# A change to a kernel

A Trainium2 kernel in raw Bass. Each change is traced through the code before it is run; then its result is given, and at the end why.

## The inputs

From the reference program:

~~~python
D_MODEL = 1024
BATCH = 1
SEQ = 512
DEPTH = 1
GRID_W = 64
CTX_LEN = 256
D_MIX = D_MODEL
D_REC = D_MIX // 2
D_ATT = D_MIX - D_REC
HEAD_DIM = 64
N_ATT_HEADS = D_ATT // HEAD_DIM
N_REC_BLOCKS = 8
REC_BLOCK = D_REC // N_REC_BLOCKS
CONV_W = 4
CONV_PAD_LEFT = 2
LRU_C = 8.0
WIN_ROWS = 8
WIN_COLS = 16
D_FF = 2816
N_MOD = 9
RES_W_FFN = 0.5
EPS = 1e-6
NEG_INF = -1e30
C_RG = D_REC
C_Q = 2 * D_REC
C_K = C_Q + D_ATT
C_V = C_K + D_ATT
D_IN = C_V + D_ATT
kernel_name = "hybrid_rglru_natten_macaron_dit_layer"
_drawn_inputs = setup_inputs
def setup_inputs(seed: int = 0) -> dict:
    key = jax.random.key(seed)
    ks = jax.random.split(key, 24)
    nrm = jax.random.normal
    f32 = jnp.float32
    lam_u = jax.random.uniform(ks[20], (DEPTH, 2, D_REC), f32, 0.9, 0.999)
    a0 = lam_u ** (1.0 / LRU_C)
    return {
        "x": nrm(ks[0], (BATCH, SEQ, D_MODEL), f32),
        "c": nrm(ks[1], (BATCH, D_MODEL), f32),
        "ctx": nrm(ks[2], (BATCH, CTX_LEN, D_MODEL), f32),
        "c_ctx": nrm(ks[3], (D_MODEL,), f32),
        "w_mod": nrm(ks[4], (DEPTH, D_MODEL, N_MOD * D_MODEL), f32) * D_MODEL ** -0.5,
        "b_mod": nrm(ks[5], (DEPTH, N_MOD * D_MODEL), f32) * 0.02,
        "norm_pre": 1.0 + 0.05 * nrm(ks[6], (DEPTH, 3, D_MODEL), f32),
        "norm_post": 1.0 + 0.05 * nrm(ks[7], (DEPTH, 3, D_MODEL), f32),
        "ffn1_w_gu": nrm(ks[8], (DEPTH, D_MODEL, 2 * D_FF), f32) * D_MODEL ** -0.5,
        "ffn1_w_down": nrm(ks[9], (DEPTH, D_FF, D_MODEL), f32) * D_FF ** -0.5,
        "ffn2_w_gu": nrm(ks[10], (DEPTH, D_MODEL, 2 * D_FF), f32) * D_MODEL ** -0.5,
        "ffn2_w_down": nrm(ks[11], (DEPTH, D_FF, D_MODEL), f32) * D_FF ** -0.5,
        "w_in": nrm(ks[12], (DEPTH, D_MODEL, D_IN), f32) * D_MODEL ** -0.5,
        "w_out": nrm(ks[13], (DEPTH, D_MIX, D_MODEL), f32) * D_MIX ** -0.5,
        "conv_w": nrm(ks[14], (DEPTH, CONV_W, D_REC), f32) * CONV_W ** -0.5,
        "conv_b": nrm(ks[15], (DEPTH, D_REC), f32) * 0.02,
        "lru_wa": nrm(ks[16], (DEPTH, 2, N_REC_BLOCKS, REC_BLOCK, REC_BLOCK), f32) * REC_BLOCK ** -0.5,
        "lru_ba": nrm(ks[17], (DEPTH, 2, D_REC), f32) * 0.02,
        "lru_wx": nrm(ks[18], (DEPTH, 2, N_REC_BLOCKS, REC_BLOCK, REC_BLOCK), f32) * REC_BLOCK ** -0.5,
        "lru_bx": nrm(ks[19], (DEPTH, 2, D_REC), f32) * 0.02,
        "lru_lambda": jnp.log(a0) - jnp.log1p(-a0),
        "na_rpb": nrm(ks[21], (DEPTH, N_ATT_HEADS, 2 * WIN_ROWS - 1, 2 * WIN_COLS - 1), f32) * 0.1,
    }
def setup_inputs(seed=0):
    import zlib
    import numpy as np
    out = dict(_drawn_inputs(seed))
    spreads = {}
    factors = {'conv_b': 3.67, 'lru_ba': 49.223, 'lru_bx': 8.0, 'na_rpb': 50.909}
    for name, (base, spread) in spreads.items():
        noise = np.random.default_rng([zlib.crc32(name.encode()), seed]).standard_normal(out[name].shape)
        drawn = base * np.exp(spread * noise) if base else spread * noise
        out[name] = __import__('jax').numpy.asarray(drawn.astype(out[name].dtype))
    for name, factor in factors.items():
        out[name] = (out[name] * factor).astype(out[name].dtype)
    return out
~~~

## The kernel

This version passes the check below. Parts that the changes do not touch are left out, as marked.

~~~python
from contextlib import ExitStack
import concourse.bass as bass
from concourse import mybir
F32 = mybir.dt.float32
F32R = mybir.dt.float32r
ALU = mybir.AluOpType
ACT = mybir.ActivationFunctionType
AX_X = mybir.AxisListType.X
P = 128
D = 1024
KC = D // P
HALF_D = D // 2
LAT, CTX = 512, 256
# ... lines 14 to 17 left out
FC = FF // P
PAIRS = FC // 2 - 1
# ... lines 20 to 25 left out
KCOLS = 32
# ... lines 27 to 39 left out
R_C, R_CC, R_BMOD, R_PRE, N_R1 = 0, 8, 16, 88, 112
# ... lines 41 to 46 left out
N_XKVQ, N_IN, N_OUT = 16, 20, 8
T_OUT = N_IN
N_MIX = T_OUT + N_OUT
MOD_GROUPS = 8
MOD_CHUNKS = 7 * KC // MOD_GROUPS
MOD_COLS = MOD_CHUNKS * P
GROUPS = [0, 3, 4, 2, 1]
# ... lines 54 to 69 left out
def known(v):
    return isinstance(v, int)
def build(nc, x, c, ctx_in, c_ctx, w_mod, b_mod, norm_pre, norm_post, w_gu1, w_dn1, w_gu2, w_dn2,
# ... lines 73 to 80 left out
    rpb_rows = nc.dram_tensor("rpb_rows", (ROWS, NH, ROWS, GRID_W), F32, kind="Internal").ap()
    rpb_full = nc.dram_tensor("rpb_full", (3, P, NH, LOCK), F32, kind="Internal").ap()
    with ExitStack() as ctx:
# ... lines 84 to 91 left out
        M_O = W_O + 3 * SLOTS * 4 * D
# ... lines 93 to 109 left out
        MRAW = at("MRAW", M_O + 18432, [P, 2, 2, MOD_COLS])
        MACC = at("MACC", M_O + 32768, [P, 2, MOD_COLS])
        MH = at("MH", M_O + 39936, [P, 2, MOD_COLS], F32R)
        ML = at("ML", M_O + 47104, [P, 2, MOD_COLS], F32R)
# ... lines 114 to 125 left out
        V = at("V", M_O + 42176, [P, HPAIRS, TOK])
# ... lines 127 to 133 left out
        def v_hi(j, cols):
            return HH[:, j, cols] if j < 8 else HL[:, j - 8, cols]
        def v_lo(j, cols):
            if j >= 8:
                return VCL[:, j - 8, cols]
            o = LAT * (j % 2)
            return (WH, WL)[j // 4][:, 4 + (j % 4) // 2, o + cols.start:o + cols.stop]
# ... lines 141 to 166 left out
        def small(name, shape, dt=F32):
# ... lines 168 to 172 left out
            assert base + so[0] <= 229344
            return t
        IDENT = small("IDENT", [P, P])
        MOD = small("MOD", [P, 72, 2])
        C1 = small("C1", [P, N_R1])
        C2 = small("C2", [P, N_R2])
        CS = small("CS", [P, KC, 2])
# ... lines 180 to 190 left out
        PS = ctx.enter_context(nc.psum_tensor("PS", [P, 8, 512], F32))
# ... lines 192 to 197 left out
        mod_in = [sem(f"mod_in{i}") for i in range(2)]
# ... lines 199 to 204 left out
        mrow_act, mrow_dve, mod01_turned, mod01_made, a_made, mod_own, mod_hi, mod_lo, mod_red, mod_made = (
            sem(n) for n in ("mrow_act", "mrow_dve", "mod01_turned", "mod01_made", "a_made", "mod_own", "mod_hi",
                             "mod_lo", "mod_red", "mod_made"))
# ... lines 208 to 213 left out
        y_ready, y_added, diag_made, grow_ps, grow_made, ysum, yg_pool, yg_dve, resid, onesr_set = (sem(n) for n in (
            "y_ready", "y_added", "diag_made", "grow_ps", "grow_made", "ysum", "yg_pool", "yg_dve", "resid",
            "onesr_set"))
# ... lines 217 to 224 left out
        PRE_T, POST_T = [NTT, NTT, NLT], [NTT, NLT, NLT]
# ... lines 226 to 233 left out
        def ffn_counts(n):
            ntok = TOK if n == 0 else LAT
            return ntok, 2 * ntok // P, n * (FC // 2), n * (PAIRS + 1) * 2 * NTT
        def added_before(n):
            return n * PAIRS * 2 * NTT
# ... lines 239 to 249 left out
        def _(sp):
            def load(s, u, src):
                if not known(u) or u > RAW[s]:
# ... lines 253 to 256 left out
                if len(src.shape) == 3:
                    dst = dst.rearrange("p (k n) -> p k n", n=src.shape[2])
                sp.dma_start(dst, src).then_inc(landed[s], 16)
            def ds(off, n):
                return slice(off, off + n) if known(off) else bass.ds(off, n)
            def at_cols(w, off, n):
                return col_range(w)[:, :, off:off + n] if known(off) else col_range(w)[:, :, bass.ds(off, n)]
            def mix_load(t):
                s, u = mix_use(t)
                if t < T_OUT:
                    src = at_cols(w_in, GROUPS[t // 4] * 512 + (t % 4) * P, P)
                else:
                    src = row_blocks(w_out)[t - T_OUT]
                load(s, u, src)
            def ffn_loads(n, w_gu, w_dn, uses, B, A, Dn):
                def up(slots, use, chunk):
                    for g in range(2):
                        load(slots[g], uses[slots[g]] + use, at_cols(w_gu, chunk * P + g * FF, P))
                def down(use, first):
                    for j in range(2):
                        r = first + j
                        src = row_blocks(w_dn)[r] if known(r) else \
                            row_blocks(w_dn)[bass.ds(r, 1)].rearrange("a p n -> p (a n)")
                        load(Dn[j], uses[Dn[j]] + use, src)
                def mod_load(i, q):
                    src = at_cols(w_mod, i * MOD_COLS + 2 * D, MOD_COLS)[:, 2 * q:2 * q + 2, :]
                    sp.dma_start(MRAW[:, q % 2, :, :], src).then_inc(mod_in[q % 2], 16)
# ... lines 284 to 291 left out
                def pair(i, last, mod=False, next_mod=False):
                    if not last:
                        up(B, i + 2, i * 2 + 4)
                    elif n == 0:
                        mix_load(0)
                        mix_load(1)
                    down(i + 1, i * 2 + 2)
                    if not last:
                        up(A, i + 2, i * 2 + 5)
                    elif n == 0:
                        mix_load(2)
                        mix_load(3)
                    if mod:
                        for q in (2, 3):
                            sp.wait_ge(mod_own, i * 16 + 4 * q - 4)
                            mod_load(i, q)
                        if next_mod:
                            for q in (0, 1):
                                sp.wait_ge(mod_own, i * 16 + 4 * q + 12)
                                mod_load(i + 1, q)
                    if mod:
                        spread_bias(i)
                first = MOD_GROUPS if n == 0 else 0
                if n == 0:
                    with sp.Fori(0, MOD_GROUPS - 1, 1) as i:
                        pair(i, False, True, True)
                    pair(MOD_GROUPS - 1, False, True)
                with sp.Fori(first, PAIRS - 1, 1) as i:
                    pair(i, False)
                pair(PAIRS - 1, True)
            def spread_bias(i):
                sp.wait_ge(rpb_put, 16 * ROWS)
                for v, first in ((0, 31), (1, 23), (2, 15)):
                    for e in range(QCOLS // MOD_GROUPS):
                        src = rpb_rows[:, :, :, ds(i * -2 + first - e, KCOLS)].rearrange("q h r x -> q (h r) x")
                        dst = rpb_full[v, ds(i * 16 + 8 * e, 8)].rearrange("q h (r x) -> q (h r) x", x=KCOLS)
                        sp.dma_start(dst, src).then_inc(rpb_spread, 16)
            sp.dma_start(R1[R_C:R_C + KC, :], c.rearrange("l (r p) -> (l r) p", p=P)).then_inc(c_in, 16)
            sp.dma_start(R1[R_CC:R_CC + KC, :], c_ctx.rearrange("(r p) -> r p", p=P)).then_inc(c_in, 16)
            for n in range(NM01):
                load(M01[n], M01[:n].count(M01[n]), row_blocks(w_mod)[n // 2][:, (n % 2) * D:(n % 2 + 1) * D])
            ffn_loads(0, w_gu1, w_dn1, U_FFN1, B1, A1, D1)
            sp.wait_ge(mod_red, MOD_GROUPS)
            for t in range(NTT):
                if t >= 2:
                    sp.wait_ge(resid, t - 1)
                sp.dma_start(XST[:, t % 2, :], x_t[t] if t < NLT else ctx_t[t - NLT]).then_inc(xst_in[t % 2], 16)
                if t == 1:
                    mix_load(4)
                    mix_load(5)
            sp.wait_ge(gw_zeroed, 1)
            for g, w in ((0, lru_wa), (1, lru_wx)):
                src = w.rearrange("l d (c two) i j -> (l two) i (d c) j", two=2)
# ... lines 345 to 358 stand in the diff
            sp.dma_start(BIASM, rpb_full[1].rearrange("p (a h) n -> p a (h n)", h=2)).then_inc(biasm_in, 16)
            sp.wait_ge(pv, NU // 2)
            for t in range(T_OUT + 2, N_MIX):
                mix_load(t)
            ffn_loads(1, w_gu2, w_dn2, U_FFN2, B2, A2, D2)
            for t in range(NLT):
                sp.wait_ge(resid, POST_N[2] + t + 1)
                sp.dma_start(out_t[t], YX[:, t, :]).then_inc(stored, 16)
            sp.wait_ge(stored, 16 * NLT)
        @block.scalar
        def _(act):
            def make_hi(s, u):
                act.wait_ge(landed[s], u * 16 + 16)
                if not (known(u) and u == 0):
                    act.wait_ge(used[s], u)
                nc.scalar.activation(WH[:, s, :], WR[:, s, :], ACT.Copy).then_inc(hi_made[s], 1)
            squares = []
            def square(src, junk, col, done):
                if squares:
                    act.wait_ge(squares[-1], squares.count(squares[-1]))
                squares.append(done)
                nc.scalar.activation(junk, src, ACT.Square, scale=D ** -0.5, accum_out=SS[:, col:col + 1]).then_inc(done, 1)
            def h_full(n):
                for k in range(KC):
# ... lines 383 to 388 left out
                        if PRE_T[n] == NTT:
                            act.wait_ge(h_lo_c, n * KC + k - 3)
                    m = 24 * n + k
                    ins = nc.scalar.activation(h32(n, k)[:, 0:LAT], PS[:, b, 0:LAT], ACT.Identity,
                                               bias=MOD[:, m, 0:1], scale=APRE[:, k, 0:1])
                    if PRE_T[n] == NTT:
                        ins = nc.scalar.activation(h32(n, k)[:, LAT:TOK], PS[:, b + 1, 0:CTX], ACT.Identity,
                                                   bias=MOD[:, m, 1:2], scale=APRE[:, k, 1:2])
                    ins.then_inc(h_32, 1)
            def ffn(n, uses, B, A, Dn):
                ntok, nj, cb, yb = ffn_counts(n)
                nh = len(token_halves(ntok))
                def silu(r, cnt, bank):
                    g = (A, B)[r][0]
                    act.wait_ge(used[g], cnt + uses[g] - cb)
                    if not (known(cnt) and cnt == 1):
                        act.wait_ge(a_lo[r], cnt - 1)
                    nc.scalar.activation(SG[:, r, 0:ntok].rearrange("p (h w) -> p h w", h=nh),
                                         PS[:, bank:bank + nh, 0:ntok // nh], ACT.Silu).then_inc(silu_made[r], 1)
                def high(r, cnt):
                    act.wait_ge(au_made[r], cnt)
                    nc.scalar.activation(AH[:, r, 0:ntok], SG[:, r, 0:ntok], ACT.Copy).then_inc(a_hi[r], 1)
                def tiles(slots, use):
# ... lines 412 to 426 stand in the diff
                    high(0, i + cb + 2)
                silu(1, cb + 1, 0)
                tiles(B, 1)
                tiles(Dn, 0)
                high(1, cb + 1)
                silu(0, cb + 1, 4)
                tiles(A, 1)
                high(0, cb + 1)
                if n == 0:
                    with act.Fori(0, MOD_GROUPS, 1) as i:
                        pair(i, True, True)
                with act.Fori(MOD_GROUPS if n == 0 else 0, PAIRS if n == 0 else PAIRS - 1, 1) as i:
                    pair(i, True)
                if n == 1:
                    pair(PAIRS - 1, False)
            def grow_out(n, dsts):
                act.wait_ge(grow_ps, n + 1)
                for dst, bank in dsts:
                    ins = nc.scalar.activation(dst.rearrange("p (a n) -> p a n", a=2), PS[:, bank:bank + 2, :], ACT.Copy)
                ins.then_inc(grow_made, 1)
            def post_squares(n):
                for t in range(POST_T[n] + (n < 2)):
                    if t < POST_T[n]:
                        if n == 1:
                            act.wait_ge(wo_done, t + 1)
                            src = PS[:, 2 * t:2 * t + 2, :].rearrange("p a n -> p (a n)")
                        else:
                            act.wait_ge(ysum, t + 1 + (NTT if n == 2 else 0))
                            src = y_acc(n // 2, t)
                        square(src, JUNK5[:, :] if n == 1 else JUNK[:, :], POST_C[n] + t, sq_post)
# ... lines 457 to 459 left out
            def load_rows(dst, r, n, src):
                act.dma_start(dst[r:r + n, :], src).then_inc(rows_in, 16)
# ... lines 462 to 468 left out
            nc.scalar.activation(CS[:, :, :].rearrange("p k a -> p a k"), PS[:, 3, 0:16].rearrange("p (a k) -> p a k", a=2),
                                 ACT.Silu).then_inc(cs_made, 1)
            load_rows(R1, R_BMOD, 72, rows128(b_mod))
# ... lines 472 to 475 left out
            for t in range(NTT):
                if t + 2 < NTT:
                    load_x(t + 2)
                r0, cnt, src = small_rows[t]
                load_rows(R2, r0, cnt, rows128(src))
# ... lines 481 to 483 left out
            nc.scalar.activation(MROW[0:2, 0:D].rearrange("p (a n) -> p a n", a=2), PS[0:2, 4:6, :],
                                 ACT.Copy).then_inc(mrow_act, 1)
# ... lines 486 to 490 left out
            nc.scalar.activation(ONESR[:, :], ONES[:, 0:2], ACT.Copy).then_inc(onesr_set, 1)
# ... lines 492 to 522 left out
            for n in range(N_IN):
                while t_hi <= n + 6 and t_hi < T_OUT + 2:
# ... lines 525 to 534 left out
            for j in range(10):
                act.wait_ge(vt, j + 1)
                nc.scalar.activation(v_hi(j, slice(0, LAT)), PS[:, j % 4, :], ACT.Copy).then_inc(vt_hi, 1)
            for j in range(RC):
                act.wait_ge(yr_f, j + 1)
                nc.scalar.activation(YRH[j], XR[:, j, 2:2 + LAT], ACT.Copy).then_inc(yr_hi, 1)
# ... lines 541 to 548 left out
            def probabilities(u):
# ... lines 550 to 552 left out
                nc.scalar.activation(PR[:, u % 2, :], PR[:, u % 2, :], ACT.Copy, scale=RDEN[:, c0:c0 + 1]).then_inc(p_made, 1)
            def transposed_hi(u):
# ... lines 555 to 557 left out
                nc.scalar.activation(PTH[:, u % 4, :], PS[:, 2 + u % 2, :], ACT.Copy).then_inc(pt_hi, 1)
            def output_hi(p):
                act.wait_ge(pv, NBLK * (p + 1))
                act.wait_ge(yr_lo, RC)
                for h in range(2):
                    ph = slice(DH * h, DH * h + DH)
                    ins = nc.scalar.activation(by_tokens(YAH, ph, p), heads_out(4 + 2 * (p % 2), ph, h), ACT.Copy)
# ... lines 565 to 577 left out
            for t in range(T_OUT + 2, N_MIX):
# ... lines 579 to 587 left out
        def _(pool):
# ... lines 589 to 593 left out
            def make_lo(s, u):
                pool.wait_ge(hi_made[s], u - RAW[s] + 1)
                nc.gpsimd.tensor_tensor(WL[:, s, :], WR[:, s, :], WH[:, s, :].bitcast(F32),
                                        ALU.subtract).then_inc(lo_made[s], 1)
            def rstd(col, t, ready, cnt, done):
                pool.wait_ge(ready, cnt)
                after_own(nc.gpsimd.tensor_scalar(MS[:, t:t + 1], SS[:, col:col + 1], EPS, None, ALU.add))
                nc.gpsimd.tensor_tensor(RS[:, col:col + 1], MS[:, t:t + 1], MHALF[:, :], ALU.pow).then_inc(done, 1)
            def diagonal_pre(n, t):
                rstd(PRE_C[n] + t, t, sq_pre, PRE_N[n] + t + 1, rstd_pre)
                pool.wait_ge(rstd_pre, PRE_N[n] + t + 1)
                r = RS[:, PRE_C[n] + t:PRE_C[n] + t + 1].broadcast_to([P, P])
                nc.gpsimd.tensor_tensor(dg(n)[:, t, :], IDENT[:, :], r, ALU.mult).then_inc(dg_made, 1)
            def h_low(n):
                for k in range(KC):
                    pool.wait_ge(h_hi, n * KC + k + 1)
                    nc.gpsimd.tensor_tensor(HL[:, k, LAT:TOK], h32(n, k)[:, LAT:TOK], HH[:, k, LAT:TOK].bitcast(F32),
                                            ALU.subtract).then_inc(h_lo_c, 1)
            def ffn(n, uses, B, A, Dn):
                def tiles(slots, use):
                    for s in slots:
                        make_lo(s, uses[s] + use)
# ... lines 616 to 618 left out
                with pool.Fori(0, PAIRS if n == 0 else PAIRS - 1, 1) as i:
# ... lines 620 to 622 left out
                if n == 1:
                    tiles(Dn, PAIRS)
            def post(n):
                for t in range(POST_T[n] + 1):
                    if n != 1 and t < POST_T[n] and t % 2 == 0:
# ... lines 628 to 632 left out
                        nc.gpsimd.tensor_tensor(YG[:, 0, :], y_acc(n // 2, t), GROW[:, 0 if t < NLT else 1, :],
                                                ALU.mult).then_inc(yg_pool, 1)
# ... lines 635 to 667 left out
            for t in range(6, T_OUT - 1):
# ... lines 669 to 682 left out
            def mask_bias(v, b):
                view = b.rearrange("p a (r x) -> p a r x", x=KCOLS)
                m = MASK[:, v, :].unsqueeze(1).unsqueeze(1).broadcast_to([P, view.shape[1], view.shape[2], KCOLS])
                nc.gpsimd.tensor_tensor(view, view, m, ALU.add).then_inc(bias_made, 1)
# ... lines 687 to 689 left out
            make_lo(*mix_use(T_OUT - 1))
            def heads(p):
# ... lines 692 to 694 left out
                else:
                    for s in ((4, 5), (0, 1))[e]:
                        pool.wait_ge(lo_made[s], mix_use((17, T_OUT - 1)[e])[1] - RAW[s] + 1)
# ... lines 698 to 700 left out
                nc.gpsimd.tensor_tensor(QL[e][:, :], Q[:, p, :], QH[e][:, :].bitcast(F32), ALU.subtract)
                nc.gpsimd.tensor_tensor(KL[e][:, :], K[:, p, :], KH[e][:, :].bitcast(F32), ALU.subtract).then_inc(qk_made, 1)
            pool.wait_ge(proj_out, N_XKVQ)
            heads(0)
            for t in range(T_OUT, T_OUT + 2):
# ... lines 706 to 709 left out
            for j in range(RC):
                pool.wait_ge(yr_hi, j + 1)
                nc.gpsimd.tensor_tensor(YRL[j], XR[:, j, 2:2 + LAT], YRH[j].bitcast(F32), ALU.subtract).then_inc(yr_lo, 1)
# ... lines 713 to 717 left out
            for t in range(T_OUT + 2, N_MIX):
# ... lines 719 to 728 left out
        def _(pe):
            def turn(n, chunks):
                last = PRE_T[n] - 1
# ... lines 732 to 739 left out
                for k in early:
# ... lines 741 to 744 left out
                    part(k, range(last - 1))
                for k in early:
                    part(k, [last - 1])
                for k in chunks:
                    if k >= 4:
                        pe.wait_ge(h_32, n * KC + k - 3)
                    part(k, [last] if k in early else range(last + 1)).then_inc(turned, 1)
            def project(s, halves, banks, wait_k=None):
                ins = None
                for k in range(KC):
                    if wait_k is not None:
                        pe.wait_ge(h_lo, wait_k + k + 1)
                        if wait_k < 2 * KC:
                            pe.wait_ge(h_lo_c, wait_k + k + 1)
                    wh, wl = WH[:, s, k * P:k * P + P], WL[:, s, k * P:k * P + P]
                    for w, h, first, last in ((wh, HH, True, False), (wh, HL, False, False), (wl, HH, False, True)):
                        for (j, sl, n), bank in zip(halves, banks):
                            ins = nc.tensor.matmul(PS[:, bank, 0:n], w, h[:, k, sl], start=(k == 0 and first),
                                                   stop=(k == KC - 1 and last))
                return ins
            def three(out_ps, lh, ll, rh, rl, first, last):
                nc.tensor.matmul(out_ps, lh, rh, start=first, stop=False)
                nc.tensor.matmul(out_ps, lh, rl, start=False, stop=False)
                return nc.tensor.matmul(out_ps, ll, rh, start=False, stop=last)
            def ffn(n, uses, B, A, Dn):
                ntok, nj, cb, yb = ffn_counts(n)
                ab = added_before(n)
                halves = token_halves(ntok)
                def up(r, use, bank, wait_k=None):
# ... lines 774 to 784 stand in the diff
                    pe.nop().then_inc(used[Dn[1]], 1)
                def down_unit(j, use, bank):
                    t, half = j // 2, j % 2
                    tk = slice(t * P, t * P + P)
                    col = slice(half * HALF_D, half * HALF_D + HALF_D)
                    for q, r in ((0, 1), (1, 0)):
                        s = Dn[q]
                        ins = three(PS[:, bank, :], AH[:, r, tk], AL[:, r, tk], WH[:, s, col], WL[:, s, col],
                                    q == 0, q == 1)
                        if j == nj - 1:
                            if q == 0:
                                ins.then_inc(used[s], 1)
                    return ins
                pe.wait_ge(h_32, n * 2 * KC + KC)
                up(1, 0, 0, wait_k=2 * n * KC)
                up(0, 0, 4)
                if n == 0:
                    pe.wait_ge(onesr_set, 1)
                def pair(i, mod):
                    pe.wait_ge(au_made[1], i + cb + 1)
                    up(1, i + 1, 0)
                    for q in range(2):
                        pe.wait_ge(lo_made[Dn[q]], i + uses[Dn[q]] - RAW[Dn[q]] + 1)
# ... lines 808 to 814 stand in the diff
                                nc.tensor.matmul(PS[:, 7, c0:c0 + 2], MH[:, r, m * P:m * P + P], ONESR[:, :],
                                                 start=True, stop=False)
                                ins = nc.tensor.matmul(PS[:, 7, c0:c0 + 2], ML[:, r, m * P:m * P + P], ONESR[:, :],
                                                       start=False, stop=True)
# ... lines 819 to 825 stand in the diff
                        if mod and j == 0:
                            reduce_mod()
# ... lines 828 to 836 stand in the diff
                for q in range(2):
                    pe.wait_ge(lo_made[Dn[q]], uses[Dn[q]] - RAW[Dn[q]] + PAIRS + 1)
                for r in range(2):
                    pe.wait_ge(a_lo[r], cb + PAIRS + 1)
                for j in range(nj):
                    if j >= 4 and j % 2 == 0:
                        pe.wait_ge(ysum, n * NTT + j // 2 - 1)
                    down_unit(j, PAIRS, 4 + j % 4).then_inc(y_ready, 1)
                release_down(yb + nj * (PAIRS + 1))
            def grow(n, streams, bank, ones, diag, ones_count):
                pe.wait_ge(ones_set, ones_count)
                pe.wait_ge(diag_made, n + 1)
                for g in range(streams):
                    for k in range(KC):
                        b = bank + 2 * g + k // 4
                        ins = nc.tensor.matmul(PS[:, b, (k % 4) * P:(k % 4) * P + P], ones[:, :],
                                               diag[:, g, k, :], start=True, stop=True)
                ins.then_inc(grow_ps, 1)
            pe.wait_ge(ident_set, 1)
            pe.wait_ge(c_in, 32)
            nc.tensor.transpose(PS[:, 3, 0:2 * KC], R1[0:2 * KC, :], IDENT[0:2 * KC, 0:2 * KC]).then_inc(c_turned, 1)
            pe.wait_ge(cs_made, 1)
            for n in range(NM01):
                s = M01[n]
                pe.wait_ge(landed[s], 16 * M01[:n].count(s) + 16)
                for half in range(2):
                    ins = nc.tensor.matmul(PS[0:2, 4 + 2 * (n % 2) + half, :], CS[:, n // 2, :],
# ... lines 864 to 909 left out
            for j in range(10):
                if j >= 4:
                    pe.wait_ge(vt_lo, j - 3)
                for t in range(HPAIRS):
                    if j < 8:
                        k0 = ROWS * KSTART[j // 2] + P * (j % 2)
                        src = V[:, t, k0:k0 + P]
                    else:
                        src = V[:, t, LAT + (j - 8) * P:LAT + (j - 7) * P]
                    ins = nc.tensor.transpose(PS[:, j % 4, t * P:t * P + P], src, IDENT[:, :])
# ... lines 920 to 968 left out
            for k in range(4):
                s, u = mix_use(T_OUT + k)
# ... lines 971 to 981 left out
            for t in range(NLT):
                tk = slice(t * P, t * P + P)
                for half in range(2):
                    col = slice(half * HALF_D, half * HALF_D + HALF_D)
                    for k in range(4):
                        s, u = mix_use(T_OUT + 4 + k)
# ... lines 988 to 993 left out
            for k in range(4):
                pe.nop().then_inc(used[mix_use(T_OUT + 4 + k)[0]], 1)
# ... lines 996 to 998 left out
        def _(dve):
# ... lines 1000 to 1004 left out
            def a_columns(n):
                g = C1[:, R_PRE + KC * n:R_PRE + KC * n + KC].unsqueeze(2).broadcast_to([P, KC, 2])
                nc.vector.scalar_tensor_tensor(out=APRE[:, :, :], in0=MOD[:, 24 * n + 8:24 * n + 16, :], scalar=1.0,
                                               in1=g, op0=ALU.add, op1=ALU.mult).then_inc(a_made, 1)
            def diagonal(n, streams, diag, res_w):
                g = C2[:, R_POST + KC * n:R_POST + KC * n + KC].unsqueeze(2).broadcast_to([P, KC, 2])
                after_own(nc.vector.scalar_tensor_tensor(out=GCOL[:, :, :], in0=MOD[:, 24 * n + 16:24 * n + 24, :],
                                                         scalar=res_w, in1=g, op0=ALU.mult, op1=ALU.mult))
                for r in range(streams):
                    for k in range(KC):
                        ins = nc.vector.tensor_scalar(diag[:, r, k, :], IDENT[:, :], GCOL[:, k, r:r + 1], None, ALU.mult)
                ins.then_inc(diag_made, 1)
            def h_high(n):
                w = TOK if PRE_T[n] == NTT else LAT
                for k in range(KC + 1):
                    if k < KC:
                        dve.wait_ge(h_32, n * KC + k + 1)
                        nc.vector.tensor_copy(HH[:, k, 0:w], h32(n, k)[:, 0:w]).then_inc(h_hi, 1)
                    if k:
                        q = k - 1
                        dve.wait_ge(h_hi, n * KC + q + 1)
                        nc.vector.tensor_tensor(HL[:, q, 0:LAT], h32(n, q)[:, 0:LAT], HH[:, q, 0:LAT].bitcast(F32),
                                                ALU.subtract).then_inc(h_lo, 1)
            def ffn(n, uses, B, A):
                ntok, nj, cb, yb = ffn_counts(n)
                nh = len(token_halves(ntok))
                def times_u(r, cnt, bank):
                    dve.wait_ge(silu_made[r], cnt)
                    g = (A, B)[r][1]
                    dve.wait_ge(used[g], cnt + uses[g] - cb)
                    s = SG[:, r, 0:ntok].rearrange("p (h w) -> p h w", h=nh)
                    nc.vector.tensor_tensor(s, s, PS[:, bank:bank + nh, 0:ntok // nh], ALU.mult).then_inc(au_made[r], 1)
                    dve.wait_ge(a_hi[r], cnt)
                    nc.vector.tensor_tensor(AL[:, r, 0:ntok], SG[:, r, 0:ntok], AH[:, r, 0:ntok].bitcast(F32),
                                            ALU.subtract).then_inc(a_lo[r], 1)
# ... lines 1040 to 1085 stand in the diff
                def rest(q):
                    dve.wait_ge(rstd_post, POST_N[n] + q + 1)
                    c0 = POST_C[n] + q
                    if n == 1:
                        yg = YX[:, NLT + q % 2, :]
                        dve.wait_ge(yg_dve, yg_b + q + 1)
                    else:
                        yg = YG[:, q % 2, :]
                        if q % 2 == 0:
                            dve.wait_ge(yg_pool, yg_pb + q // 2 + 1)
                        else:
                            dve.wait_ge(yg_dve, yg_b + q // 2 + 1)
                    x0 = YX[:, q, :]
                    if n == 0:
                        dve.wait_ge(xst_in[q % 2], 16 * (q // 2 + 1))
                        x0 = XST[:, q % 2, :]
                    nc.vector.scalar_tensor_tensor(out=YX[:, q, :], in0=yg, scalar=RS[:, c0:c0 + 1], in1=x0, op0=ALU.mult,
                                                   op1=ALU.add).then_inc(resid, 1)
                yg_b, yg_pb = (0, NTT // 2, NTT // 2 + NLT)[n], (0, 0, NTT // 2)[n]
                for t in range(tiles):
                    if n == 1:
                        if t == 0:
                            dve.wait_ge(grow5_made, 1)
# ... lines 1109 to 1111 left out
                        nc.vector.tensor_tensor(YX[:, NLT + t % 2, :], PS[:, 2 * t:2 * t + 2, :].rearrange("p a n -> p (a n)"),
                                                GROW5[:, :], ALU.mult).then_inc(yg_dve, 1)
# ... lines 1114 to 1119 left out
                    nc.vector.tensor_tensor(y2, y2, PS[:, b:b + 2, :], ALU.add).then_inc(ysum, 1)
                    if t % 2 == 1:
# ... lines 1122 to 1126 left out
                        nc.vector.tensor_tensor(YG[:, 1, :], y, GROW[:, 0 if t < NLT else 1, :], ALU.mult).then_inc(yg_dve, 1)
# ... lines 1128 to 1134 left out
            nc.vector.tensor_copy(C1[:, :], PS[:, 2, 0:N_R1]).then_inc(c1_made, 1)
# ... lines 1136 to 1138 left out
            nc.vector.tensor_tensor(MOD[:, 0:2 * KC, :], PS[:, 4, 0:4 * KC].rearrange("p (m a) -> p m a", a=2),
                                    C1[:, R_BMOD:R_BMOD + 2 * KC].unsqueeze(2).broadcast_to([P, 2 * KC, 2]),
                                    ALU.add).then_inc(mod01_made, 1)
# ... lines 1142 to 1147 left out
            after_own(nc.vector.tensor_scalar(neg, lam, -1.0, None, ALU.mult))
            nc.vector.tensor_tensor(neg, neg, lam, ALU.max).then_inc(lam_abs, 1)
            dve.wait_ge(lam_exp, 1)
            after_own(nc.vector.tensor_scalar(s2, e, 2.0, None, ALU.add))
            after_own(nc.vector.reciprocal(s1, s2))
            after_own(nc.vector.tensor_tensor(s1, s1, e, ALU.mult))
            after_own(nc.vector.tensor_tensor(s2, s1, s1, ALU.mult))
            after_own(nc.vector.tensor_scalar(acc, s2, 1.0 / 19, None, ALU.mult))
            for d in (17, 15, 13, 11, 9, 7, 5, 3):
                after_own(nc.vector.scalar_tensor_tensor(out=acc, in0=acc, scalar=1.0 / d, in1=s2, op0=ALU.add, op1=ALU.mult))
            after_own(nc.vector.scalar_tensor_tensor(out=acc, in0=acc, scalar=1.0, in1=s1, op0=ALU.add, op1=ALU.mult))
            after_own(nc.vector.tensor_scalar(mn, lam, 0.0, LRU_C, ALU.min, ALU.mult))
            nc.vector.scalar_tensor_tensor(out=LOGC[:, :], in0=acc, scalar=-2.0 * LRU_C, in1=mn, op0=ALU.mult,
                                           op1=ALU.add).then_inc(logc_made, 1)
# ... lines 1162 to 1166 left out
            def project_out(n):
# ... lines 1168 to 1175 left out
                elif g == 3:
                    ins = nc.vector.tensor_scalar(Q[:, t, :].rearrange("p (c r) -> p r c", r=ROWS),
                                                  PS[:, b, :].rearrange("p (r c) -> p r c", r=ROWS), DH ** -0.5, None,
                                                  ALU.mult)
# ... lines 1180 to 1185 left out
            def conv(cc):
# ... lines 1187 to 1190 left out
                after_own(nc.vector.tensor_scalar(XC[:, :], XR[:, cc, 0:SCANW], w[0], C2[:, R_CB + cc:R_CB + cc + 1],
                                                  ALU.mult, ALU.add))
                for j in range(1, 4):
                    ins = nc.vector.scalar_tensor_tensor(out=XC[:, :], in0=XR[:, cc, j:j + SCANW], scalar=w[j],
                                                         in1=XC[:, :], op0=ALU.mult, op1=ALU.add)
# ... lines 1196 to 1198 left out
            def rec_unit(r):
# ... lines 1200 to 1204 left out
                after_own(nc.vector.tensor_tensor(r1, r1, XC[:, :], ALU.mult))
                dve.wait_ge(r_at, r + 1)
                after_own(nc.vector.tensor_tensor(u, a, a, ALU.mult))
                nc.vector.scalar_tensor_tensor(out=u, in0=u, scalar=1.0, in1=T3[:, :], op0=ALU.add,
                                               op1=ALU.mult).then_inc(om_made, 1)
                dve.wait_ge(root, r + 1)
                after_own(nc.vector.tensor_tensor(u, u, r1, ALU.mult))
# ... lines 1212 to 1214 left out
                last = CTX0 + (CTX - 1 if d == 0 else 0)
                after_own(nc.vector.tensor_tensor_scan(part(hs, CTX0, CTX), part(a, CTX0, CTX), part(u, CTX0, CTX), 0.0,
                                                       ALU.mult, ALU.add))
                if d == 0:
                    nc.vector.tensor_tensor_scan(y, a[:, 0:LAT], u[:, 0:LAT], hs[:, last:last + 1],
                                                 ALU.mult, ALU.add).then_inc(scanned, 1)
                else:
                    after_own(nc.vector.tensor_tensor_scan(part(hs, 0, LAT), part(a, 0, LAT), part(u, 0, LAT),
                                                           hs[:, last:last + 1], ALU.mult, ALU.add))
                    dve.wait_ge(scanned, r)
                    nc.vector.tensor_tensor(y, y, hs[:, 0:LAT], ALU.add).then_inc(scanned, 1)
# ... lines 1226 to 1238 left out
            for j in range(RC):
                y = XR[:, j, 2:2 + LAT]
                dve.wait_ge(gelu_out, j + 1)
                nc.vector.tensor_tensor(y, y, GR[:, j, :], ALU.mult).then_inc(yr_f, 1)
            for j in range(10):
                if j == 8:
                    s, u = mix_use(T_OUT)
                    dve.wait_ge(lo_made[s], u - RAW[s] + 1)
                dve.wait_ge(vt_hi, j + 1)
                nc.vector.tensor_tensor(v_lo(j, slice(0, LAT)), PS[:, j % 4, :], v_hi(j, slice(0, LAT)).bitcast(F32),
                                        ALU.subtract).then_inc(vt_lo, 1)
            dve.wait_ge(bias_made, 3)
            def row_max(u):
# ... lines 1252 to 1258 left out
                nc.vector.tensor_tensor(s, s, bias.rearrange("p (r x) -> p x r", r=ROWS), ALU.add).then_inc(biased, 1)
# ... lines 1260 to 1262 left out
            def transposed_lo(u):
                dve.wait_ge(pt_hi, u + 1)
                nc.vector.tensor_tensor(PTL[:, u % 4, :], PS[:, 2 + u % 2, :], PTH[:, u % 4, :].bitcast(F32),
                                        ALU.subtract).then_inc(pt_lo, 1)
# ... lines 1267 to 1270 left out
            def output_lo(p):
                dve.wait_ge(ya_hi, p + 1)
                dve.wait_ge(grow5_made, 1)
                for h in range(2):
                    ph = slice(DH * h, DH * h + DH)
                    ins = nc.vector.tensor_tensor(by_tokens(YAL, ph, p), heads_out(4 + 2 * (p % 2), ph, h),
                                                  by_tokens(YAH, ph, p).bitcast(F32), ALU.subtract)
# ... lines 1278 to 1312 left out
~~~

## The check

Each version is built for the chip and then run in the instruction-level simulator with its race detector on. The run must end, and the outputs must be finite and agree with the reference within bounds. A version can fail by a data race, a semaphore race, a deadlock, NaN or inf, wrong values, a read of memory that it has not written, or a refusal by the build. The simulator fills memory that was never written with NaN and refuses most reads of bytes that still belong to an earlier tile.

## Change 1, to the kernel above

~~~diff
--- before.py
+++ after.py
@@ -345,14 +345,14 @@
                 for h in range(2):
                     dst = GW[DH * h:DH * h + DH, g].rearrange("p d c n -> p (d c) n")[:, :, DH * h:DH * h + DH]
                     sp.dma_start(dst, src[h]).then_inc(gw_in, 16)
-            for t in range(6, 17):
+            for t in range(6, T_OUT):
                 mix_load(t)
             s, u = mix_use(11)
             sp.wait_ge(used[s], u + 1)
             sp.wait_ge(rpb_spread, 16 * 3 * QCOLS)
             sp.dma_start(BIAS0, rpb_full[0]).then_inc(bias_in, 16)
             sp.dma_start(BIAS3, rpb_full[2]).then_inc(bias_in, 16)
-            for t in range(17, T_OUT + 2):
+            for t in range(T_OUT, T_OUT + 2):
                 mix_load(t)
             s, u = mix_use(N_IN - 1)
             sp.wait_ge(used[s], u + 1)
@@ -412,15 +412,15 @@
                     for s in slots:
                         make_hi(s, uses[s] + use)
                 def pair(i, whole, mod=False):
-                    if mod:
-                        act.wait_ge(mod_own, i * 16 + 16)
-                        nc.scalar.activation(MH[:, :, :], MACC[:, :, :], ACT.Copy).then_inc(mod_hi, 1)
                     silu(1, i + cb + 2, 0)
                     if whole:
                         tiles(B, i + 2)
                     act.wait_ge(y_ready, i * nj + yb + nj)
                     high(1, i + cb + 2)
                     tiles(Dn, i + 1)
+                    if mod:
+                        act.wait_ge(mod_own, i * 16 + 16)
+                        nc.scalar.activation(MH[:, :, :], MACC[:, :, :], ACT.Copy).then_inc(mod_hi, 1)
                     silu(0, i + cb + 2, 4)
                     if whole:
                         tiles(A, i + 2)
@@ -774,11 +774,11 @@
                     slots = (A, B)[r]
                     for g, s in enumerate(slots):
                         pe.wait_ge(lo_made[s], uses[s] - RAW[s] + use + 1)
-                        if g == 1 and r == 0 and not known(use):
+                        if g == 1 and r == 0 and not (known(use) and use == 0):
                             pe.wait_ge(y_added, (use - 1) * nj + ab + nj)
                         bk = bank + 2 * g
                         project(s, halves, [bk, bk + 1], wait_k if g == 0 else None).then_inc(used[s], 1)
-                        if g == 0 and r == 0 and not known(use):
+                        if g == 0 and r == 0 and not (known(use) and use == 0):
                             release_down((use - 1) * nj + yb + nj)
                 def release_down(y_count):
                     pe.wait_ge(y_ready, y_count)
@@ -808,7 +808,7 @@
                     for r in range(2):
                         pe.wait_ge(a_lo[r], i + cb + 1)
                     def reduce_mod():
-                        pe.wait_ge(mod_lo, i + 1)
+                        pe.wait_ge(mod_lo, i)
                         for m in range(MOD_CHUNKS):
                             for r in range(2):
                                 c0 = 4 * m + 2 * r
@@ -819,7 +819,7 @@
                         ins.then_inc(mod_red, 1)
                     for j in range(nj):
                         if mod and j == 3:
-                            pe.wait_ge(mod_made, i + 1)
+                            pe.wait_ge(mod_made, i)
                         if j >= 4:
                             pe.wait_ge(y_added, i * nj + ab + j - 3)
                         down_unit(j, i, 4 + j % 4).then_inc(y_ready, 1)
@@ -828,9 +828,10 @@
                     pe.wait_ge(y_added, i * nj + ab + nj - 2)
                     up(0, i + 1, 4)
                 if n == 0:
-                    with pe.Fori(0, MOD_GROUPS, 1) as i:
+                    pair(0, False)
+                    with pe.Fori(1, MOD_GROUPS + 1, 1) as i:
                         pair(i, True)
-                with pe.Fori(MOD_GROUPS if n == 0 else 0, PAIRS, 1) as i:
+                with pe.Fori(MOD_GROUPS + 1 if n == 0 else 0, PAIRS, 1) as i:
                     pair(i, False)
                 pe.wait_ge(au_made[1], cb + PAIRS + 1)
                 grow(2 * n, 2 if n == 0 else 1, 0, ONES, DIAG if n == 0 else DIAG2, (1, 3)[n])
@@ -1040,46 +1041,55 @@
                 times_u(1, cb + 1, 2)
                 times_u(0, cb + 1, 6)
                 dve.wait_ge(y_zeroed, n + 1)
-                def pair(i, mod=False, last=False):
+                def mod_products(i, blocks):
+                    for k in blocks:
+                        if k % 2 == 0:
+                            dve.wait_ge(mod_in[(k // 2) % 2], i * 32 + 16 * (k // 4) + 16)
+                        for r in range(2):
+                            src = MRAW[:, (k // 2) % 2, k % 2, :]
+                            if k == 0:
+                                ins = nc.vector.tensor_scalar(MACC[:, r, :], src, CS[:, 0, r:r + 1], None, ALU.mult)
+                            else:
+                                dve.wait_ge(mod_own, i * 16 + 2 * k + r - 1)
+                                ins = nc.vector.scalar_tensor_tensor(
+                                    out=MACC[:, r, :], in0=src, scalar=CS[:, k, r:r + 1], in1=MACC[:, r, :],
+                                    op0=ALU.mult, op1=ALU.add)
+                            ins.then_inc(mod_own, 1)
+                def pair(i, mod=False, reduced=False, last=False):
                     if mod:
-                        for k in range(KC):
-                            if k % 2 == 0:
-                                dve.wait_ge(mod_in[(k // 2) % 2], i * 32 + 16 * (k // 4) + 16)
-                            for r in range(2):
-                                src = MRAW[:, (k // 2) % 2, k % 2, :]
-                                if k == 0:
-                                    ins = nc.vector.tensor_scalar(MACC[:, r, :], src, CS[:, 0, r:r + 1], None, ALU.mult)
-                                else:
-                                    dve.wait_ge(mod_own, i * 16 + 2 * k + r - 1)
-                                    ins = nc.vector.scalar_tensor_tensor(
-                                        out=MACC[:, r, :], in0=src, scalar=CS[:, k, r:r + 1], in1=MACC[:, r, :],
-                                        op0=ALU.mult, op1=ALU.add)
-                                ins.then_inc(mod_own, 1)
-                        dve.wait_ge(mod_hi, i + 1)
-                        nc.vector.tensor_tensor(ML[:, :, :], MACC[:, :, :], MH[:, :, :].bitcast(F32),
-                                                ALU.subtract).then_inc(mod_lo, 1)
-                        dve.wait_ge(mod_lo, i + 1)
-                        dve.wait_ge(mod_red, i + 1)
-                        bm = C1[:, bass.ds(i * MOD_CHUNKS + 16 + R_BMOD, MOD_CHUNKS)].unsqueeze(2).broadcast_to([P, MOD_CHUNKS, 2])
-                        nc.vector.tensor_tensor(MOD[:, bass.ds(i * MOD_CHUNKS + 16, MOD_CHUNKS), :],
-                                                PS[:, 7, 0:4 * MOD_CHUNKS].rearrange("p (m r a) -> p m r a", r=2, a=2)[:, :, :, 0], bm,
-                                                ALU.add).then_inc(mod_made, 1)
+                        mod_products(i, range(KC // 2))
+                    if reduced:
+                        dve.wait_ge(mod_red, i)
+                        cols = bass.ds(i * MOD_CHUNKS + 16 - MOD_CHUNKS, MOD_CHUNKS)
+                        bm = C1[:, bass.ds(i * MOD_CHUNKS + 16 + R_BMOD - MOD_CHUNKS, MOD_CHUNKS)]
+                        nc.vector.tensor_tensor(MOD[:, cols, :],
+                                                PS[:, 7, 0:4 * MOD_CHUNKS].rearrange("p (m r a) -> p m r a", r=2, a=2)[:, :, :, 0],
+                                                bm.unsqueeze(2).broadcast_to([P, MOD_CHUNKS, 2]), ALU.add).then_inc(mod_made, 1)
                     for j in range(nj):
                         dve.wait_ge(y_ready, i * nj + yb + j + 1)
                         y = y_acc(n, j // 2)[:, HALF_D * (j % 2):HALF_D * (j % 2) + HALF_D]
                         nc.vector.tensor_tensor(y, y, PS[:, 4 + j % 4, :], ALU.add).then_inc(y_added, 1)
                     times_u(1, i + cb + 2, 2)
+                    if mod:
+                        mod_products(i, range(KC // 2, KC))
+                        dve.wait_ge(mod_hi, i + 1)
+                        nc.vector.tensor_tensor(ML[:, :, :], MACC[:, :, :], MH[:, :, :].bitcast(F32),
+                                                ALU.subtract).then_inc(mod_lo, 1)
+                        dve.wait_ge(mod_lo, i + 1)
                     if last:
                         dve.wait_ge(mod_made, MOD_GROUPS)
                         diagonal(0, 2, DIAG, 0.5)
                     times_u(0, i + cb + 2, 6)
+                assert MOD_GROUPS == PAIRS - 2
                 if n == 0:
-                    with dve.Fori(0, MOD_GROUPS, 1) as i:
-                        pair(i, True)
-                with dve.Fori(MOD_GROUPS if n == 0 else 0, PAIRS - 1 if n == 0 else PAIRS, 1) as i:
-                    pair(i)
-                if n == 0:
-                    pair(PAIRS - 1, False, True)
+                    pair(0, mod=True)
+                    with dve.Fori(1, MOD_GROUPS, 1) as i:
+                        pair(i, mod=True, reduced=True)
+                    pair(MOD_GROUPS, reduced=True)
+                    pair(PAIRS - 1, last=True)
+                else:
+                    with dve.Fori(0, PAIRS, 1) as i:
+                        pair(i)
             def post(n):
                 tiles = POST_T[n]
                 yb = {0: PAIRS * 2 * NTT, 2: (PAIRS + 1) * 2 * NTT + PAIRS * 2 * NLT}.get(n)
~~~

### Trace

1. The hunks, in order.
 - SP: `mix_load` for t = 17, 18, 19 moves ahead of the `used[s]`/`rpb_spread` waits and the BIAS0/BIAS3 DMAs (T_OUT = 20). Touches `landed`, `bias_in`, WR slots.
 - ACT: the MH copy (waits `mod_own`, increments `mod_hi`) moves from the head of `pair` to after `tiles(Dn, i + 1)`.
 - PE `up`: two guards change from `not known(use)` to `not (known(use) and use == 0)`. Touches `y_added`, `y_ready`, `used[Dn[1]]`.
 - PE `pair`: waits become `mod_lo >= i` (in `reduce_mod`) and `mod_made >= i` (at j = 3). Touches MH, ML and bank 7.
 - PE loops: `pair(0, False)`, then i = 1..8 with mod, then i = 9.
 - DVE: products split k = 0..3 and k = 4..7 around the y additions; the bank 7 read becomes `reduced`, for group i-1. Touches MRAW, MACC, ML, MOD, C1 and `mod_own`/`mod_lo`/`mod_made`.

2. Constants. D_FF = 2816 gives FC = 22 and PAIRS = 10. MOD_GROUPS = 8 and MOD_CHUNKS = 7, so `assert MOD_GROUPS == PAIRS - 2` holds. For n = 0, TOK = 768, nj = 12, and cb, yb and ab are 0.

3. Hunk 1. Does loading 17..19 earlier overwrite live raw weights or block SP for ever? `heads` pairs slots (4, 5) with tile 17 and (0, 1) with tile 19: 17, 18, 19 go to slots 5, 0, 1 after tiles 11, 14, 15. `load` keeps its own guard for `u > RAW[s]`; its body is left out, but it is untouched. The Pool loop `range(6, T_OUT - 1)` covers tiles 11, 14 and 15 before the `mask_bias` definition and before `make_lo(*mix_use(T_OUT - 1))`, so these loads do not need the bias loads behind them. The Pool loop body is left out. BIAS0 and BIAS3 must live beside tiles 17..19 in either order, since in the old order those loads followed the bias DMAs and attention came later. `bias_in` and `rpb_spread` counts are unchanged. No failure shows in the printed lines.

4. PE `up` guards. With `pair(0, False)` the index is the integer 0, so `up(0, 1, 4)` has the known use 1. The new guard takes the branch: `y_added >= 0*12 + 12`, and `release_down(12)` gives one increment to `used[Dn[1]]`. The old guard would have skipped both. The initial `up(0, 0, 4)` has use 0 and skips, as it should. In the Fori loops the branch is taken. Releases therefore come once per pair for all ten, then `release_down(yb + nj * (PAIRS + 1))`. The counts are kept.

5. Matching the groups. DVE pairs 0..7 produce groups 0..7, with `mod_lo` reaching i+1 in pair i. PE pair i, i = 1..8, waits `mod_lo >= i` and reduces group i-1.
 - First: PE pair 1 waits 1, met by DVE pair 0; `mod_red` becomes 1; DVE pair 1 waits 1 and writes MOD columns 1*7+16-7 = 16..22.
 - Middle: i = 4 gives columns 37..43.
 - Last: PE pair 8 reduces group 7; DVE `pair(MOD_GROUPS, reduced=True)` waits `mod_red >= 8` and writes 65..71, ending at the 72 of MOD.
 The bias starts at the same column plus R_BMOD = 16, so the last is C1 81..87, just below R_PRE = 88. `mod_made` reaches 8, the value `pair(PAIRS - 1, last=True)` waits for before `diagonal`. Subtraction on a loop value already appears in the SP wait `i * 16 + 4 * q - 4`. `bass.ds(65, 7)` with an integer is a constant slice.

6. MH and ML now live into the next pair. Can ACT overwrite MH for group i while PE still reads group i-1? ACT waits `mod_own >= i*16+16`. Those last increments come from `mod_products(i, range(KC // 2, KC))`, which DVE issues after its own `dve.wait_ge(mod_red, i)` in the same pair. `mod_red` is on the last matmul of the reduction, and the Trainium skill states that matmuls complete in program order. MH is free. ML is written later on the same DVE queue, so the same wait covers it. MACC for group i+1 starts at k = 0 after DVE waited `mod_hi >= i+1` (the ACT read) and `mod_lo >= i+1` (its own read). Closed.

7. Accumulation across the split. For k = 4, r = 0 the wait is `mod_own >= i*16+7`; for r = 1 it is i*16+8. Each names the previous write to the same MACC row. Although y additions and `times_u` lie between, they do not touch MACC. The sum order is unchanged.

8. MRAW. Quarter 2 (slot 0) is loaded after `mod_own >= i*16+4`, when blocks 0 and 1 are done; quarter 3 after i*16+8. DVE waits for them at k = 4 and k = 6 with `mod_in` i*32+32. The next group's quarter 0 waits i*16+12, quarter 1 i*16+16. Each reload follows consumption of the earlier transfer on that semaphore, so two DMAs never share a count in flight, the hazard the Trainium skill's DMA page describes.

9. Does a cycle close, now that `mod_own >= i*16+16` comes late in DVE pair i? SP in pair i issues B, Dn and A loads before any mod wait. The weights PE needs in pair i (B i+1, Dn i, A i+1) were issued in SP pair i-1 or earlier. DVE's first half needs quarters 0 and 1, also issued in pair i-1. Then it waits `mod_red >= i`; PE issues the reduction after `down_unit(0, ...)`, with `mod_lo >= i` from DVE pair i-1. PE stops at j = 3 on `mod_made >= i`, which DVE gives next, before its y additions.

10. The ACT part of that chain: `y_ready` completes, then `high(1, i + 2)`, then `tiles(Dn, i + 1)`, then the MH wait. DVE needs `a_hi[1] >= i+2` inside `times_u(1, ...)`; `high(1)` is ahead of the MH wait, so it is met. `tiles(Dn)` needs `release_down` in PE's `up(0, i + 1, 4)`, which follows the first gate projection and needs only PE's own `y_ready`. That projection uses A i+1, made in ACT pair i-1. After the second half DVE waits `mod_hi >= i+1`; ACT supplies it before `silu(0)`, and DVE then waits for `silu_made[0]` in `times_u(0)`. The orders agree on both queues and no cycle is left.

11. Bank 7. Before the reduction in pair i, PE waits `a_lo[r] >= i+1`, so `times_u(0, i + 1, 6)` has read banks 6 and 7. After it, units 1 and 2 write banks 5 and 6 while DVE reads bank 7; these are different banks. Unit 3 writes bank 7 only after `mod_made >= i`. Each MH/ML pair has its own two columns and runs `start=True` then `start=False` in succession, so the cleared bits of earlier finished columns do no harm; DVE reads data, not bits. PE pair 9 has no `mod_made` wait, but pair 8 already waited for 8.

12. Tail. SP waits `mod_red >= MOD_GROUPS` before XST loads, so the later reduction in pair 8 still precedes reuse of that area by XST. The remaining overlays are left out. `diagonal` follows `mod_made >= 8`, and n = 1 keeps its Fori(0, PAIRS).

13. Weighing: the riskiest access is ACT's MH write over the group PE may still be reading; DVE's `mod_red` wait ahead of the final `mod_own` increments orders it. The unseen overlays and slot guard leave some doubt. The forecast is a pass.

Verdict before the run: it passes the check (chance of passing: 85 in 100).

### Result

The version passed the check.

## Why change 1 passed

A near version failed with a data race:

~~~text
PsumBankConflict: PSUM bank conflict (core 0): PE WRITE(PS) and the earlier DVE READ(PS) both use PSUM bank 6, partitions 0-31, and nothing orders them: the earlier instruction is DVE instruction #62 and engine PE is only synchronized with DVE instructions through #61.
Prior Instruction I-5801 : DVE TensorTensor wait:S[y_ready]>=11 out=[dt.float32@YX_49_set+5120:[[6144, 128], [1, 512]]] in=[dt.float32@YX_49_set+5120:[[6144, 128], [1, 512]], dt.float32@PS_set+3072:[[4096, 128], [1, 512]]] op=AluOpType.add  update:S[y_added]++1
[cut]
~~~

From that version to this one:

~~~diff
--- before.py
+++ after.py
@@ -775,9 +775,9 @@
                     for g, s in enumerate(slots):
                         pe.wait_ge(lo_made[s], uses[s] - RAW[s] + use + 1)
-                        if g == 1 and r == 0 and not known(use):
+                        if g == 1 and r == 0 and not (known(use) and use == 0):
                             pe.wait_ge(y_added, (use - 1) * nj + ab + nj)
                         bk = bank + 2 * g
                         project(s, halves, [bk, bk + 1], wait_k if g == 0 else None).then_inc(used[s], 1)
-                        if g == 0 and r == 0 and not known(use):
+                        if g == 0 and r == 0 and not (known(use) and use == 0):
                             release_down((use - 1) * nj + yb + nj)
                 def release_down(y_count):
~~~

The change unrolls PE's first pair as `pair(0, False)`, so `up(0, i + 1, 4)` is called with the Python integer 1. The weak place is the guard in `up`. With `not known(use)` that call would skip `pe.wait_ge(y_added, (use - 1) * nj + ab + nj)`.

For use 1 the wait is `y_added >= 12`. Without it PE has only `pe.wait_ge(y_added, i * nj + ab + nj - 2)`, that is 10, before it writes the banks of the second projection, g = 1, which `times_u` multiplies in. With bank 4 and g = 1, `bk = bank + 2 * g` gives banks 6 and 7. Unit j = 10 of `down_unit(j, i, 4 + j % 4)` uses bank 6, and DVE reads it as its eleventh addition.

The near version's message names that read: DVE waits `y_ready >= 11`, reads bank 6, and PE is ordered only through the instruction before it. The message does not print PE's wait; the bank and count fit this matmul.

The line that keeps it right is `not (known(use) and use == 0)`: use 1 waits for all 12 additions. The rule, that two engines may not use one PSUM bank and quadrant unordered, is in the message and in the Trainium skill's PSUM page. The same edit restores `release_down` for pair 0; its effect alone was not run.

On a chip. No chip run of this version is shown, and a pass in the simulator leaves that open.

The trace in hindsight. The forecast was right. Step 4 found the deciding guard: "The old guard would have skipped both". It treated this mainly as a count kept; the banks 6 and 7 and the gap between 10 and 12 additions were not drawn, and the last step named the MH write as the riskiest access instead. Steps 6, 9 and 11 hold against the code: `mod_red >= i` precedes the final `mod_own` increments, and `mod_made >= i` precedes unit 3 on bank 7.

Steps 3 and 12 rested on left-out lines (the Pool loop, the slot guard, the overlays); the pass settles those doubts for the simulator.

To carry over. When a loop's first trip is unrolled with a constant index, check every guard that tells a constant from a loop value: a wait skipped for the old prologue call may now be skipped for a trip that needs it.
